# A change to a kernel

A Trainium2 kernel in Tile. Each change is traced through the code before it is run; then its result is given, and at the end why.

## The inputs

From the reference program:

~~~python
D_MODEL = 1024
BATCH = 1
SEQ = 512
DEPTH = 2
HEAD_DIM = 64
EPS = 1e-6
LRU_WIDTH = D_MODEL // 2
LRU_BLOCKS = 8
LRU_BLOCK = LRU_WIDTH // LRU_BLOCKS
LRU_CONV = 4
LRU_C = 8.0
SB_HEADS = 8
SB_WIDTH = SB_HEADS * HEAD_DIM
Q_BLOCK = 128
N_EVEN_SPLITS = 5
SWA_HEADS = D_MODEL // HEAD_DIM
SWA_KV_HEADS = 4
SWA_GROUP = SWA_HEADS // SWA_KV_HEADS
WINDOW = 128
D_FF = 2816
FFN_CONV = 3
N_EVEN = (DEPTH + 1) // 2
N_ODD = DEPTH // 2
kernel_name = "hybrid_rglru_stickbreak_swasink_convffn"
_drawn_inputs = setup_inputs
def setup_inputs(seed: int = 0) -> dict:
    key = jax.random.key(seed)
    ks = iter(jax.random.split(key, 40))
    def nrm(shape, scale):
        return jax.random.normal(next(ks), shape, jnp.float32) * scale
    d = D_MODEL
    u = jax.random.uniform(next(ks), (N_EVEN, LRU_WIDTH), jnp.float32, minval=0.9, maxval=0.999)
    a0 = u ** (1.0 / LRU_C)
    lam = jnp.log(a0) - jnp.log1p(-a0)
    return {
        "x": nrm((BATCH, SEQ, d), 1.0),
        "c": nrm((BATCH, d), 1.0),
        "ada_w": nrm((DEPTH, d, 6 * d), 0.5 * d ** -0.5),
        "ada_b": nrm((DEPTH, 6 * d), 0.02),
        "norm_mix_g": 1.0 + nrm((DEPTH, d), 0.02),
        "norm_ffn_g": 1.0 + nrm((DEPTH, d), 0.02),
        "ev_w_in": nrm((N_EVEN, d, N_EVEN_SPLITS * LRU_WIDTH), d ** -0.5),
        "ev_conv_w": nrm((N_EVEN, LRU_CONV, LRU_WIDTH), LRU_CONV ** -0.5),
        "ev_conv_b": nrm((N_EVEN, LRU_WIDTH), 0.02),
        "ev_wa": nrm((N_EVEN, LRU_BLOCKS, LRU_BLOCK, LRU_BLOCK), LRU_BLOCK ** -0.5),
        "ev_ba": nrm((N_EVEN, LRU_WIDTH), 0.02),
        "ev_wx": nrm((N_EVEN, LRU_BLOCKS, LRU_BLOCK, LRU_BLOCK), LRU_BLOCK ** -0.5),
        "ev_bx": nrm((N_EVEN, LRU_WIDTH), 0.02),
        "ev_lam": lam,
        "ev_qn_g": 1.0 + nrm((N_EVEN, HEAD_DIM), 0.02),
        "ev_kn_g": 1.0 + nrm((N_EVEN, HEAD_DIM), 0.02),
        "ev_w_out": nrm((N_EVEN, LRU_WIDTH + SB_WIDTH, d), (LRU_WIDTH + SB_WIDTH) ** -0.5),
        "od_w_in": nrm((N_ODD, d, (SWA_HEADS + 2 * SWA_KV_HEADS) * HEAD_DIM), d ** -0.5),
        "od_qn_g": 1.0 + nrm((N_ODD, HEAD_DIM), 0.02),
        "od_kn_g": 1.0 + nrm((N_ODD, HEAD_DIM), 0.02),
        "od_sinks": nrm((N_ODD, SWA_HEADS), 1.0),
        "od_w_out": nrm((N_ODD, SWA_HEADS * HEAD_DIM, d), (SWA_HEADS * HEAD_DIM) ** -0.5),
        "ffn_w_gate": nrm((DEPTH, d, D_FF), d ** -0.5),
        "ffn_w_up": nrm((DEPTH, d, D_FF), d ** -0.5),
        "ffn_conv_w": nrm((DEPTH, FFN_CONV, D_FF), FFN_CONV ** -0.5),
        "ffn_conv_b": nrm((DEPTH, D_FF), 0.02),
        "ffn_w_down": nrm((DEPTH, D_FF, d), D_FF ** -0.5),
    }
def setup_inputs(seed=0):
    import zlib
    import numpy as np
    out = dict(_drawn_inputs(seed))
    spreads = {}
    factors = {'norm_mix_g': 8.0,
     'norm_ffn_g': 6.561,
     'ev_conv_b': 3.915,
     'ev_ba': 8.0,
     'ev_bx': 8.0,
     'ev_qn_g': 8.0,
     'ev_kn_g': 8.0,
     'od_qn_g': 8.0,
     'od_kn_g': 8.0,
     'od_sinks': 64.0,
     'ffn_conv_b': 8.0}
    for name, (base, spread) in spreads.items():
        noise = np.random.default_rng([zlib.crc32(name.encode()), seed]).standard_normal(out[name].shape)
        drawn = base * np.exp(spread * noise) if base else spread * noise
        out[name] = __import__('jax').numpy.asarray(drawn.astype(out[name].dtype))
    for name, factor in factors.items():
        out[name] = (out[name] * factor).astype(out[name].dtype)
    return out
~~~

## The kernel

This version passes the check below. Parts that the changes do not touch are left out, as marked.

~~~python
from contextlib import ExitStack
import numpy as np
import concourse.bass as bass
import concourse.tile as tile
from concourse import mybir
from concourse._compat import with_exitstack
F32 = mybir.dt.float32
F32R = mybir.dt.float32r
BF16 = mybir.dt.bfloat16
AF = mybir.ActivationFunctionType
ALU = mybir.AluOpType
P = 128
S = 512
D = 1024
KC = D // P
NB = S // P
DFF = 2816
NFF = DFF // P
PLAIN = (NFF, 4)
PAIRS = [tuple(range(n, NFF, 2)) for n in PLAIN]
NWS = [4 * len(p) + 3 for p in PAIRS]
DOWN_AT = ((9, 17), (10, 18))
EPS = 1e-6
NEG = -1.0e30
_COLS = {}
# ... lines 26 to 32 stand in the diff
    _COLS[_name] = (_n, _w)
    _n += _w
NCOLS = _n
UNITS = {}
_u = 0
for _name, _w in (
    ("l0_qk", 8), ("l0_v", 4), ("l0_xr", 4), ("l0_gr", 4), ("l0_outA", 4), ("l0_outB", 4),
    ("g0", PLAIN[0]), ("u0", PLAIN[0]),
    ("l1_k", 2), ("l1_v", 2), ("l1_q", 8), ("l1_outA", 4), ("l1_outB", 4), ("g1", PLAIN[1]), ("u1", PLAIN[1]),
    ("d0", 16), ("d1", 16),
):
    UNITS[_name] = _u
    _u += _w
NUNITS = _u
# ... lines 47 to 57 stand in the diff
    wpool = ctx.enter_context(tc.tile_pool(name="wpool", bufs=4))
    work = ctx.enter_context(tc.tile_pool(name="work", bufs=2))
    pmm = ctx.enter_context(tc.tile_pool(name="pmm", bufs=4, space=bass.MemoryType.PSUM))
    paux = ctx.enter_context(tc.tile_pool(name="paux", bufs=8 - 4, space=bass.MemoryType.PSUM))
    def mm_bank(name):
        return pmm.tile([P, 512], F32, tag="mm", name=name)
    def aux_bank(name):
        return paux.tile([P, 512], F32, tag="aux", name=name)
    def bank(sel, name):
        return aux_bank(name) if sel else mm_bank(name)
    def raw_tile(name):
        return wpool.tile([P, 1024], F32, tag="raw", name=name, bufs=3)
    def pin(i):
        return tc.keep_in_program_order(i)
    c_s = const.tile([P, D], F32, name="c_s")
    col = const.tile([P, NCOLS], F32, name="col")
    x = const.tile([P, KC, S], F32, name="x")
    hpool = ctx.enter_context(tc.tile_pool(name="hpool", bufs=1))
    def h_tiles(name):
        return [hpool.tile([P, KC, S], F32R, tag=f"h{i}", name=f"{name}_{i}") for i in range(2)]
    hh, hl = h_tiles("h0")
    cs = const.tile([P, 128 + 256 + 66], F32, name="cs")
    csb = const.tile([P, 256], BF16, name="csb")
# ... lines 81 to 85 left out
    ones = const.tile([P, P], F32, name="ones")
    zero = const.tile([P, 1], F32, name="zero")
    epst = const.tile([P, 1], F32, name="epst")
    gg = const.tile([P, 2], F32, name="gg")
    s8 = const.tile([P, 8], F32, name="s8")
    nsink = const.tile([P, 16], F32, name="nsink")
    dummy = const.tile([P, 1], F32, name="dummy")
    nsh = const.tile([P, KC], F32, name="nsh")
    nc.sync.dma_start(c_s, cvec.to_broadcast([P, D]))
    V.memset(ones, 1.0 / D)
    V.memset(zero, 0.0)
    V.memset(epst, EPS)
    def head_sums(st, s, c, i=0, first=True, last=True):
        PE.matmul(st[32 * c:32 * c + 32], eblk[:, 32 - i:64 - i], s, start=first, stop=last,
                  tile_position=(0, 32 * c))
    def head_columns(dst, st, nc_, name):
        n = 32 * nc_
        msb = work.tile([P, S], F32, tag="sd", name=f"msb_{name}", bufs=1)
        V.tensor_copy(msb[:n], st[:n])
        tq = aux_bank(f"tq_{name}")
        for t in range(NB):
            PE.transpose(tq[:, t * P:t * P + n], msb[:n, t * P:(t + 1) * P], ident[:n, :n])
        tv = tq.rearrange("p (t c i) -> p t c i", t=NB, c=4)[:, :, :nc_, :dst.shape[3]]
        A.activation(dst, tv, AF.Sqrt, bias=epst)
        V.reciprocal(dst, dst)
    def head_spread(b, d, c):
        e = work.tile([P, NB, P], F32, tag="sq", name=f"e_{c}")
        ev = e.rearrange("p t (i k) -> p t i k", i=2)
        src = d[:, :, c, 0:2].unsqueeze(3).to_broadcast([P, NB, 2, 64])
        A.activation(ev, src, AF.Copy)
        for t in range(NB):
            PE.matmul(b[:, t * P:(t + 1) * P], e[:, t], ident, start=True, stop=True)
    def C(name, i=0, w=1):
        o, n = _COLS[name]
        assert i + w <= n
        return col[:, o + i:o + i + w]
    def fetch(i):
        raw = raw_tile(f"raw_{i}")
        nc.sync.dma_start(raw, wu[i])
        return raw
    def prep(i, raw=None, pin=lambda i: i, into=None):
        raw = raw or fetch(i)
        if into is None:
            into = [wpool.tile([P, 1024], F32R, tag=t, name=f"{t}_{i}") for t in ("whi", "wlo")]
        hi, lo = into
        pin(A.activation(hi, raw, AF.Copy))
        pin(V.tensor_tensor(out=lo, in0=raw, in1=hi.bitcast(F32), op=ALU.subtract))
# ... lines 133 to 140 left out
    def prefetch(ahead, pin=lambda i: i):
        while pending and len(ready) < ahead:
            key = pending.pop(0)
            ready[key] = prep(key, None, pin)
    def take(key, ahead=3, pin=lambda i: i):
        if key in spare:
            return spare.pop(key)
        prefetch(1, pin)
        r = ready.pop(key)
        prefetch(ahead, pin)
        return r
    def unit(name, i=0):
        return UNITS[name] + i
    def split(dst_hi, dst_lo, src, pin=lambda i: i):
        pin(A.activation(dst_hi, src, AF.Copy))
        pin(V.tensor_tensor(out=dst_lo, in0=src, in1=dst_hi.bitcast(F32), op=ALU.subtract))
    def copy(on_act, dst, src):
        if on_act:
            A.activation(dst, src, AF.Copy)
        else:
            V.tensor_copy(dst, src)
    def mm3(out, whi, wlo, rhi, rlo, first, last):
        PE.matmul(out, whi, rhi, start=first, stop=False)
        PE.matmul(out, whi, rlo, start=False, stop=False)
# ... lines 165 to 171 stand in the diff
        return t
    def ada_col(l, s, m, t):
# ... lines 174 to 189 stand in the diff
        g = C(("nfg" if ffn else "nmg") + str(l), m, w)
        V.scalar_tensor_tensor(
            out=gs[:, 2 * l + ffn, m:m + w], in0=ada_ap(l, 4 if ffn else 1, m, w), scalar=1.0,
            in1=g, op0=ALU.add, op1=ALU.mult)
    class Norm:
        def __init__(self, l, ffn):
            self.l, self.ffn, self.tag = l, ffn, f"{l}_{ffn}"
            self.acc = work.tile([P, S], F32, tag="acc", name=f"acc_{self.tag}", bufs=1)
            self.r = None
            self.place = None
        def square(self, m, sl, pin=lambda i: i):
            if m == 0:
                A.activation(self.acc[:, sl], x[:, 0, sl], AF.Square)
                return
            s = work.tile([P, S], F32, tag="sq", name=f"sq_{self.tag}_{m}_{sl.start}")
            pin(A.activation(s[:, sl], x[:, m, sl], AF.Square))
            V.tensor_tensor(out=self.acc[:, sl], in0=self.acc[:, sl], in1=s[:, sl], op=ALU.add)
        def rstd(self, sl, parts=None, pin=lambda i: i, b=None):
            parts = parts or [self.acc[:, sl]]
            self.b = b or aux_bank(f"ms_{self.tag}_{sl.start}")
            n = 2 * len(parts)
            for i, a_ in enumerate(parts):
                for j in range(2):
                    k = 2 * i + j
                    pin(PE.matmul(self.b[:, j:j + 1], a_[:, j * P:(j + 1) * P], ones[:, 0:1], start=k == 0, stop=k == n - 1))
            self.d = work.tile([P, 2], F32, tag="sd2", name=f"sd_{self.tag}_{sl.start}")
            pin(A.activation(self.d, self.b[:, 0:2], AF.Sqrt, bias=epst))
            pin(V.reciprocal(self.d, self.d))
        def spread(self, pin=lambda i: i):
            for j in range(2):
                pin(PE.matmul(self.b[:, 256 + j * P:256 + (j + 1) * P], self.d[:, j:j + 1].to_broadcast([P, P]), ident,
                              start=True, stop=True))
            return self.b[:, 256:512]
        def keep(self, b, sl, pin=lambda i: i):
            if self.r is None:
                self.r = work.tile([P, S], F32, tag="rstd", name=f"rstd_{self.tag}", bufs=1)
            pin(A.activation(self.r[:, sl], b, AF.Copy))
        def chunk(self, m, sl, r=None, pin=lambda i: i, between=lambda: None, then=lambda w: None):
            l, ffn = self.l, self.ffn
            if self.place is None:
                t = work.tile([P, S], F32, tag="ht", name=f"ht_{self.tag}_{m}_{sl.start}")[:, sl]
            else:
                t = self.place(m, sl)
            pin(V.scalar_tensor_tensor(out=t, in0=x[:, m, sl], scalar=gs[:, 2 * l + ffn, m:m + 1],
                                       in1=self.r[:, sl] if r is None else r, op0=ALU.mult, op1=ALU.mult))
            w = between()
            sh = ada_ap(l, 3 if ffn else 0, m)
            pin(A.activation(hh[:, m, sl], t, AF.Identity, bias=sh))
            then(w)
            pin(V.scalar_tensor_tensor(out=hl[:, m, sl], in0=t, scalar=sh, in1=hh[:, m, sl].bitcast(F32),
                                       op0=ALU.add, op1=ALU.subtract))
            return w
        def half(self, sl, pin=lambda i: i):
            with tc.high_priority():
                b = self.spread(pin)
                for m in range(KC):
                    self.chunk(m, sl, b)
        def start(self, sl, pin=lambda i: i):
            with tc.high_priority():
# ... lines 249 to 251 left out
    def proj(bank, w, sl=FULL):
        for k in range(KC):
            ws = slice(k * P, (k + 1) * P)
            mm3(bank[:, sl], w[0][:, ws], w[1][:, ws], hh[:, k, sl], hl[:, k, sl], k == 0, k == KC - 1)
    def add_x(bank, l, s, m, sl):
        V.scalar_tensor_tensor(out=x[:, m, sl], in0=bank[:, sl], scalar=ada_ap(l, s, m), in1=x[:, m, sl],
                               op0=ALU.mult, op1=ALU.add)
    keep = ctx.enter_context(tc.tile_pool(name="keep", bufs=1))
# ... lines 260 to 262 left out
    pers = lay0.enter_context(tc.tile_pool(name="l0", bufs=1))
    q2 = [pers.tile([P, 4, S], F32R, name=f"q0_{i}") for i in range(2)]
    k2 = [pers.tile([P, 4, S], F32R, name=f"k0_{i}") for i in range(2)]
    kl = [pers.tile([P, 4, S], F32R, name=f"kl0_{i}") for i in range(2)]
    xcs = pers.tile([P, 2, 2, S], F32R, tag="v", name="xcs")
    rkq = pers.tile([P, NB, 4, 4], F32, name="rkq")
    nrq = pers.tile([P, NB, 4, 4], F32, name="nrq")
    first_w = kept("first_w", [P, 2, D], F32)
    first = {}
    def load_first(s, m):
        t = first_w[s][:, m % 2]
        nc.sync.dma_start(t, adaw[0, s * 8 + m])
        first[s, m] = t
    def first_col(s, m):
        return pin(ada_col(0, s, m, first[s, m]))
    qk_raw = {}
    def fetch_qk(m):
        load_first(1, m)
        load_first(0, m)
        qk_raw[m] = fetch(pending.pop(0))
    nc.gpsimd.dma_start(col[:, :64], cols[:, :64])
    nc.gpsimd.dma_start(cs[:, 0:128], cst[:, 0:128])
    for m in range(0, KC, 2):
        nc.sync.dma_start(x[:, m:m + 2], xT[:, m:m + 2])
    fetch_qk(0)
    fetch_qk(1)
    pin(A.activation(c_s, c_s, AF.Silu))
    preload(AF.Sqrt)
    nrm = Norm(0, 0)
    ms = aux_bank("ms0")
    warm = aux_bank("warm")
    def busy(n):
        for _ in range(n):
            pin(PE.matmul(warm[:, :P], ones, ones, start=True, stop=True))
    busy(34)
    with tc.high_priority():
        acc = None
        for m in range(0, KC, 2):
            s = wpool.tile([P, 2, S], F32, tag="whi", name=f"sq0_{m}")
            pin(A.activation(s, x[:, m:m + 2], AF.Square))
            pin(V.tensor_tensor(out=s[:, 0], in0=s[:, 0], in1=s[:, 1], op=ALU.add))
            if m in (2, 4):
                pin(V.tensor_tensor(out=s[:, 0], in0=s[:, 0], in1=acc, op=ALU.add))
            acc = s[:, 0]
            if m >= 4:
                for j in range(NB):
                    pin(PE.matmul(ms[:, j:j + 1], acc[:, j * P:(j + 1) * P], ones[:, 0:1], start=m + j == 4,
                                  stop=m + j == KC - 2 + NB - 1))
                busy(m // 2 - 2)
        sd = work.tile([P, NB], F32, tag="sd2", name="sd0")
        pin(A.activation(sd, ms[:, 0:NB], AF.Sqrt, bias=epst))
        first_col(1, 0)
        make_gs(0, 0, 0, 1)
        pin(V.reciprocal(sd, sd))
        first_col(0, 0)
        rb = aux_bank("rb0")
        for j in range(NB):
            pin(PE.matmul(rb[:, j * P:(j + 1) * P], sd[:, j:j + 1].to_broadcast([P, P]), ident, start=True, stop=True))
        busy(2)
        def first_weights():
            raw = qk_raw.pop(0)
            whi, wlo = (wpool.tile([P, 1024], F32R, tag=n, name=f"{n}_0") for n in ("whi", "wlo"))
            pin(V.tensor_copy(whi, raw))
            return whi, wlo, raw
        whi, wlo, raw = nrm.chunk(0, FULL, rb, pin, first_weights, lambda w:
                                  pin(V.tensor_tensor(out=w[1], in0=w[2], in1=w[0].bitcast(F32), op=ALU.subtract)))
        nrm.keep(rb, FULL, pin)
    def rg_tile(name):
        return pers.tile([P, S], F32, tag="rg", name=name, bufs=8)
    banks = [bank(b >= 4, f"qk{b}") for b in range(8)]
    def qk(m, w):
        for b in range(8):
            ws = slice(b * P, (b + 1) * P)
            mm3(banks[b], w[0][:, ws], w[1][:, ws], hh[:, m], hl[:, m], False, m == KC - 1)
    for a_, b_ in ((whi, hh), (wlo, hh), (whi, hl)):
        for b in range(8):
            PE.matmul(banks[b], a_[:, b * P:(b + 1) * P], b_[:, 0], start=a_ is whi and b_ is hh, stop=False)
    fetch_qk(2)
    for m in range(1, KC):
# ... lines 342 to 344 left out
        w = nrm.chunk(m, FULL, None, pin, lambda: prep(unit("l0_qk", m), qk_raw.pop(m), pin))
        if m == 1:
            nc.sync.dma_start(col[:, 64:], cols[:, 64:])
            nc.sync.dma_start(cs[:, 128:], cst[:, 128:])
            nc.sync.dma_start(csb, cstb)
        if m + 2 < KC:
            fetch_qk(m + 2)
        if m == 4:
            sp = softplus_exp(nc, const, C("lam", 0, 4))
            preload(AF.Sqrt)
        qk(m, w)
    prefetch(2)
    kraw = [rg_tile(f"kraw{c}") for c in range(4)]
    qlo = keep.tile([P, 4, S], F32R, tag="y0", name="qlo")
# ... lines 359 to 363 left out
            s[b] = work.tile([P, S], F32, tag="ht" if b < 4 else "sq", name=f"sqk_{b}", bufs=2)
# ... lines 365 to 378 left out
        pin(V.scalar_tensor_tensor(out=gg[:, l:l + 1], in0=C(f"qg{l}"), scalar=0.125, in1=C(f"kg{l}"),
                                   op0=ALU.mult, op1=ALU.mult))
    head_columns(rkq, st, 4, "0")
    V.tensor_scalar(out=nrq, in0=rkq, scalar1=-1.0, scalar2=None, op0=ALU.mult)
    for c in range(4):
        b = aux_bank(f"rk{c}")
        head_spread(b, rkq, c)
        kn = work.tile([P, S], F32, tag="ht", name=f"kn_{c}")
        V.scalar_tensor_tensor(out=kn, in0=kraw[c], scalar=gg[:, 0:1], in1=b, op0=ALU.mult, op1=ALU.mult)
# ... lines 388 to 392 left out
    ada_step(ADA_STEPS[0])
    yh, yl = kept("y", [P, 4, S])
    for pair in ((0, 1), (2, 3)):
        r, ig, a, xc, bg, ge = {}, {}, {}, {}, {}, {}
        for c in pair:
            bx = mm_bank(f"xr{c}")
            proj(bx, take(unit("l0_xr", c)))
            ada_step(ADA_STEPS[1])
            xc[c] = rg_tile(f"xc{c}")
            A.activation(xc[c], bx, AF.Identity, bias=C("cb", c), scale=C("cw", 12 + c))
            for s in (1, 2, 3):
                V.scalar_tensor_tensor(out=xc[c][:, s:], in0=bx[:, :S - s], scalar=C("cw", (3 - s) * 4 + c),
                                       in1=xc[c][:, s:], op0=ALU.mult, op1=ALU.add)
        for c in pair:
# ... lines 407 to 409 left out
            nc.sync.dma_start(graw[:, :256], gate[c])
            gw = work.tile([P, 2, 256], F32R, tag="sq", name=f"gw{c}")
            gwh, gwl = gw[:, 0], gw[:, 1]
            split(gwh, gwl, graw[:, :256])
            pr, pi = aux_bank(f"pr{c}"), aux_bank(f"pi{c}")
# ... lines 415 to 418 left out
            pin(A.activation(r[c], pr, AF.Sigmoid, bias=C("ba", c)))
            pin(A.activation(ig[c], pi, AF.Sigmoid, bias=C("bx", c)))
            V.tensor_tensor(out=ig[c], in0=ig[c], in1=xc[c], op=ALU.mult)
        for c in pair:
            bg[c] = mm_bank(f"gr{c}")
            proj(bg[c], take(unit("l0_gr", c)))
            ada_step(ADA_STEPS[2])
# ... lines 426 to 429 left out
        for c in pair:
            a2 = rg_tile(f"a2{c}")
            A.activation(a2, a[c], AF.Square)
            V.scalar_tensor_tensor(out=r[c], in0=a2, scalar=1.0, in1=r[c], op0=ALU.add, op1=ALU.mult)
# ... lines 434 to 436 left out
        for c in pair:
            pin(A.activation(r[c], r[c], AF.Sqrt))
            V.tensor_tensor(out=ig[c], in0=ig[c], in1=r[c], op=ALU.mult)
            V.tensor_tensor_scan(out=a[c], data0=a[c], data1=ig[c], initial=0.0, op0=ALU.mult, op1=ALU.add)
            V.tensor_tensor(out=ge[c], in0=a[c], in1=ge[c], op=ALU.mult)
            split(yh[:, c], yl[:, c], ge[c])
    vb = [mm_bank(f"v{t}") for t in range(NB)]
    for u in range(4):
        w = take(unit("l0_v", u))
        for kk in range(2):
            k = 2 * u + kk
            sl = slice(kk * 512, (kk + 1) * 512)
            for t in range(NB):
                ts = slice(t * P, (t + 1) * P)
                mm3(vb[t], hh[:, k, ts], hl[:, k, ts], w[0][:, sl], w[1][:, sl], k == 0, k == KC - 1)
        ada_step(ADA_STEPS[3])
    wts = [hpool.tile([P, KC * S], F32, tag=f"h{i}", name=f"wt_{i}") for i in range(2)]
    slots = [wts[0][:, o:o + 1280] for o in (0, 1280, 2560)] + [wts[1][:, 2048 + o:2048 + o + 1280] for o in (0,)]
# ... lines 455 to 457 left out
    for t in range(NB):
        A.activation(v[:, t], vb[t], AF.Copy)
# ... lines 460 to 467 left out
    def att_z(h):
# ... lines 469 to 471 left out
        for i in range(NB):
# ... lines 473 to 475 left out
            PE.matmul(z[:, :n], q2[h % 2][:, c, qs], k2[h % 2][:, c, :n], start=True, stop=False)
            PE.matmul(z[:, :n], q2[h % 2][:, c, qs], kl[h % 2][:, c, :n], start=False, stop=False)
            PE.matmul(z[:, n - P:n], identb, maskb, start=False, stop=True)
# ... lines 479 to 481 left out
            V.tensor_tensor_scan(out=w[i][:, ::-1], data0=sm[:, 0:n][:, ::-1], data1=w[i][:, ::-1],
                                 initial=0.0, op0=ALU.mult, op1=ALU.add)
        state["w", h] = w
    def att_t(h):
        w = state.pop(("w", h))
        wt = slots[h % 4]
        for ji, js in enumerate(((0,), (1, 3), (2,))):
# ... lines 489 to 491 left out
            for j in js:
                for i in range(j, NB):
                    PE.transpose(tb[:, o:o + P], w[i][:, j * P:(j + 1) * P], ident)
# ... lines 495 to 497 left out
    def att_o(c):
        wt = [state.pop(("t", 2 * c + i)) for i in range(2)]
        av = mm_bank(f"av{c}")
        for j in range(NB):
            n = S - j * P
            ws = slice(toff[j], toff[j] + n)
            for i in range(2):
                h = 2 * c + i
                PE.matmul(av[i * 64:i * 64 + 64, j * P:S], v[:, j, h * 64:(h + 1) * 64], wt[i][:, ws],
                          start=j == 0, stop=j == NB - 1, tile_position=(0, i * 64))
        split(q2[0][:, c], q2[1][:, c], av)
    def out_m(w, l, m, srch, srcl, sl=FULL, mid=None):
        b = aux_bank(f"o{l}_{m}_{sl.start}")
        for k in range(4):
            ws = slice((m % 2) * 512 + k * P, (m % 2) * 512 + (k + 1) * P)
            i = mm3(b[:, sl], w[0][:, ws], w[1][:, ws], srch[:, k, sl], srcl[:, k, sl], k == 0, k == 3)
# ... lines 514 to 522 left out
    def tail(nrm, run, ms, before=lambda: None):
# ... lines 524 to 535 left out
        nrm.start(HALVES[0], pin)
        for m in ms[:cut]:
            nrm.square(m, HALVES[1], pin)
        for m in ms[cut:]:
            run(m, HALVES[1], spread if m == ms[-1] else None)
            nrm.square(m, HALVES[1], pin)
    def out_tail(l, srch, srcl, tiles, place=None):
        nrm = Norm(l, 1)
        nrm.place = place
        for u in range(2):
            if u == 1:
                prep_spare([unit(f"{n}{l}", 1) for n in ("g", "u")], tiles)
            out_unit(take(unit(f"l{l}_outB", u)), l, u, srch, srcl, FULL, nrm)
# ... lines 549 to 558 stand in the diff
            att_t(s_ - at)
        if s_ < 8:
            att_z(s_)
        if s_ == 1:
            v_steps()
# ... lines 564 to 572 stand in the diff
            ws = slice(k * P, (k + 1) * P)
            for b, w in pairs:
                mm3(b[:, sl], w[0][:, ws], w[1][:, ws], hh[:, k, sl], hl[:, k, sl], k == 0, k == KC - 1)
    def ffn(l, nrm, nxt=None, before=None, after=None, b11=None, b21=None):
        LO, HI = HALVES
        steps = PAIRS[l]
        NST, PL = len(steps), PLAIN[l]
        with tc.tile_pool(name=f"ffn{l}", bufs=2) as pool:
            G, ah, al = nc.gpsimd, {}, {}
            def act_tiles(name, shape=(P, S), dtype=F32R):
                return [pool.tile(list(shape), dtype, tag=t, name=f"{t}{name}", bufs=8 if NST else 9) for t in ("ah", "al")]
            def finish(f, bg, bu, sign):
                t = pool.tile([P, S], F32, tag="gt", name=f"gt{l}_{f}")
                A.activation(t, bg, AF.Identity, bias=C(f"fb{l}", f), scale=C(f"fw{l}", 44 + f))
                for s in (1, 2):
                    V.scalar_tensor_tensor(out=t[:, s:], in0=bg[:, :S - s], scalar=C(f"fw{l}", (2 - s) * 22 + f),
                                           in1=t[:, s:], op0=ALU.mult, op1=ALU.add)
                A.activation(t, t, AF.Silu)
                def close():
                    V.scalar_tensor_tensor(out=t, in0=bu, scalar=sign, in1=t, op0=ALU.mult, op1=ALU.mult)
# ... lines 593 to 604 left out
            rings = {"raw": (3, []), "a12": (1, []), "sw": (4, []), "adaw": (2, []), "w": (4, [])}
            class Item:
# ... lines 607 to 617 left out
                def tile(self):
                    assert self.room(), self.name
                    rings[self.tag][1].append(self)
                    bufs = rings[self.tag][0]
                    p = wpool if self.tag in ("raw", "adaw") else pool
                    self.t = p.tile([P, 1024], F32, tag=self.tag, name=f"r_{self.name}", bufs=bufs)
# ... lines 624 to 629 left out
                def sum(self):
# ... lines 631 to 634 left out
                    if self.plus is not None:
                        G.dma_start(self.t, self.plus, accum_op=ALU.add)
                    elif self.base is not None:
# ... lines 638 to 640 left out
                        G.tensor_tensor(out=self.t, in0=self.base[0].t, in1=self.base[1].t, op=ALU.add)
                        for b in self.base:
                            b.left -= 1
                def prep(self, pin=lambda i: i):
# ... lines 645 to 647 left out
                    rings["w"][1].append(Held(self))
                    n = self.width
                    hi, lo = (wpool.tile([P, 1024], F32R, tag=t, name=f"{t}_{self.name}") for t in ("whi", "wlo"))
# ... lines 651 to 659 left out
            for i in range(NST):
                b = [ws[l * NWS[0] + 4 * i + j] for j in range(4)]
# ... lines 662 to 664 left out
                s2 = Item(f"s2_{l}_{i}", None, "adaw", base=(s1, a11))
                s4 = Item(f"s4_{l}_{i}", None, "adaw", base=(s2, a12))
                blocks.append({"A": a11, "B": s3, "C": s4, "D": a22, "E": a12, "F": s1, "G": s2})
            def pair_of(t):
                return [t[:, i] for i in range(2)]
            if NST:
                n1 = pair_of(pool.tile([P, 2, 4, 256], F32R, tag="n1", name=f"n1_{l}", bufs=1))
            ks = [slice(0, 4), slice(4, 8)]
            p11, p21, p22, t4 = ([h[:, ks[k], sl] for h in (hh, hl)] for k, sl in ((0, LO), (1, LO), (1, HI), (0, HI)))
            def add_to(a, b):
                for i in range(2):
                    G.dma_start(a[i], b[i], accum_op=ALU.add)
            def split_form(dst, src, neg=False):
                for i in range(2):
                    hi, lo = (d[:, 2 * i:2 * i + 2] for d in dst)
                    pin(A.activation(hi, src[i], AF.Copy, scale=-1.0 if neg else 1.0))
                    if neg:
                        pin(V.scalar_tensor_tensor(out=lo, in0=src[i], scalar=-1.0, in1=hi.bitcast(F32),
                                                   op0=ALU.mult, op1=ALU.subtract))
# ... lines 684 to 688 left out
            def product(i, slot):
                w, b = blocks[i][slot].w, forms[slot]
                for j in range(2):
                    s = st[i].setdefault(j, {})
                    if slot == "A":
                        s["y"] = aux_bank(f"y{l}_{i}_{j}")
# ... lines 695 to 697 left out
                    for k in range(4):
                        o = j * 512 + k * P
                        m = [PE.matmul(out, w[a][:, o:o + P], b[c][:, k], start=slot in "AEF" and k + a + c == 0,
# ... lines 701 to 706 left out
                    if slot == "A":
                        s["p1"] = work.tile([P, S], F32, tag="sq", name=f"p1_{l}_{i}_{j}")
                        A.activation(s["p1"][:, LO], y[:, LO], AF.Copy)
                    elif slot == "F":
                        s["p5"] = work.tile([P, S], F32, tag="ht", name=f"p5_{l}_{i}_{j}")
                        A.activation(s["p5"][:, LO], x[:, HI], AF.Copy)
                        V.tensor_tensor(out=x[:, LO], in0=x[:, LO], in1=s["p1"][:, LO], op=ALU.add)
                    elif slot == "G":
                        V.tensor_tensor(out=x[:, HI], in0=y[:, LO], in1=s["p5"][:, LO], op=ALU.add)
                    elif slot == "B":
                        V.tensor_tensor(out=y[:, HI], in0=y[:, LO], in1=s["p5"][:, LO], op=ALU.add)
                    elif slot == "C":
                        s["close"] = finish(steps[i] + j, x, y, -1.0)
                    elif slot == "D":
                        s["close"]()
            def out_x(b, m, sl):
                add_x(b, l, 5, m, sl)
                if nxt is None:
                    nc.sync.dma_start(outT[:, m, sl], x[:, m, sl])
# ... lines 726 to 757 left out
            def job(it, run, us, done=True):
# ... lines 759 to 761 left out
                order.append((it, run, done))
            def slot(i, n):
                job(blocks[i][n], lambda w: product(i, n), 2.8)
            def plain(f):
                b = {}
                def run(n, w):
                    b[n] = bank(n == "u", f"{n}{l}_{f}")
                    proj(b[n], w)
                    if n == "u":
                        finish(f, b["g"], b["u"], 1.0)()
                        if l == 0:
                            ada_step(3)
                for n in ("g", "u"):
                    job(Item(f"{n}{l}_{f}", wu[UNITS[f"{n}{l}"] + f], "raw"), lambda w, n=n: run(n, w), 5.5)
            def downs(gi):
                for m in range(KC):
                    job(Item(f"d{l}_{gi}_{m}", wu[UNITS[f"d{l}"] + 8 * gi + m], "raw"),
                        lambda w, m=m: down(gi, m, w), 5.5)
            tails = [Item(f"dt{l}_{i}", ws[l * NWS[0] + 4 * NST + i], "raw") for i in range(3)]
# ... lines 781 to 797 left out
            if NST:
                slot(NST - 1, "C")
                slot(NST - 1, "D")
            job(tails[1], lambda w: (down_part(2, w), down_part(3, w)), 5.5)
            job(tails[2], down_rest, 5.5)
            last = [Item(f"d{l}_2_{m}", w6[l * 4 + m - 4], "raw", 768) for m in range(4, KC)]
            for m in range(4, KC if nxt is None else KC - 2):
                sls = HALVES if m == KC - 1 else (FULL,)
                job(last[m - 4], lambda w, m=m, sls=sls: down_last(m, w, sls), 4.1)
            seen = []
            for it, _, _ in order:
                if it not in seen:
                    seen.append(it)
# ... lines 811 to 813 left out
            def loads(c):
                now, full = order[c][0].at, set()
                for it in list(to_load):
                    if it.at - it.lead > now:
                        break
                    if it.t is None and (it.tag in full or not it.room()):
                        full.add(it.tag)
# ... lines 821 to 851 left out
            if NST:
                n2, t3 = (pair_of(t) for t in kept(f"forms{l}", [P, 2, 4, 256]))
                forms = {"A": p11, "B": t3, "C": p22, "D": t4, "E": p21, "F": n1, "G": n2}
                f11, f21 = twos(b11), twos(b21)
                def shift(t, ms, sign):
                    for i, m in enumerate(ms):
                        pin(A.activation(t[i // 2][:, i % 2], t[i // 2][:, i % 2], AF.Identity,
                                         bias=ada_ap(l, 3, m) if sign > 0 else nsh[:, m:m + 1], scale=sign))
# ... lines 860 to 864 left out
                def make_n2():
                    for a, b in zip(f11, b22):
                        pin(V.tensor_tensor(out=a, in0=a, in1=b, op=ALU.add))
# ... lines 868 to 877 left out
            for f in range(2):
                finish(f, early[2 * f], early[2 * f + 1], 1.0)()
                if l == 0:
                    ada_step(3)
            for c, (it, run, done) in enumerate(order):
                loads(c)
                sums(c)
                preps(c)
                it.prep()
                run(it.w)
                if done:
                    it.held.left = 0
                if c in todo:
# ... lines 891 to 903 stand in the diff
    def before_l1():
        ada_need(1, 1)
        ada_need(1, 0)
        make_gs(1, 0)
    def kv_start():
        kb = [mm_bank(f"k1_{c}") for c in range(2)]
        vb = [bank(t >= 2, f"v1_{t}") for t in range(NB)]
        kw = [take(unit("l1_k", c), 1, pin) for c in range(2)]
        vw = [take(unit("l1_v", u)) for u in range(2)]
        for sl in HALVES:
            if sl is HALVES[1]:
                nrm1.start(sl)
                nrm1.half(sl)
                prefetch(2)
            proj2(list(zip(kb, kw)), sl)
            for t in (0, 1) if sl is HALVES[0] else (2, 3):
                ts = slice(t * P, (t + 1) * P)
                for k in range(KC):
                    w, ws = vw[k // 4], slice(k % 4 * 256, (k % 4 + 1) * 256)
                    mm3(vb[t][:, :256], hh[:, k, ts], hl[:, k, ts], w[0][:, ws], w[1][:, ws], k == 0, k == KC - 1)
# ... lines 924 to 928 left out
    fx = ctx.enter_context(tc.tile_pool(name="fx", bufs=1))
    b11, b21 = (fx.tile([P, 4, 256], F32, name=n) for n in ("b11", "b21"))
    lay1 = ExitStack()
    pl = lay1.enter_context(tc.tile_pool(name="l1", bufs=1))
    q2 = [pl.tile([P, KC, S], F32R, name=f"q1_{i}") for i in range(2)]
    oh, ol = q2
    kh, kl = kept("k1", [P, 4, S])
# ... lines 936 to 938 left out
    kraw = pl.tile([P, 2, S], F32, tag="sc", name="kraw1", bufs=3)
    st = aux_bank("stk1")
    s = [work.tile([P, S], F32, tag="sq", name=f"sqk1_{c}", bufs=2) for c in range(2)]
# ... lines 942 to 944 left out
    for c in range(2):
        head_sums(st, s[c], c)
    head_columns(rk, st, 2, "k1")
    V.tensor_scalar(out=nsink, in0=C("sinks", 0, 16), scalar1=-1.0, scalar2=None, op0=ALU.mult)
    for t in range(NB):
        V.tensor_copy(v1[:, t], vb[t][:, :256])
    for c in range(2):
        b = aux_bank(f"rk1_{c}")
        head_spread(b, rk, c)
        kn = work.tile([P, S], F32, tag="ht", name=f"kn1_{c}")
        V.scalar_tensor_tensor(out=kn, in0=kraw[:, c], scalar=gg[:, 1:2], in1=b, op0=ALU.mult, op1=ALU.mult)
# ... lines 956 to 962 left out
    def swa_s(kv, n):
# ... lines 964 to 967 left out
        sb = [aux_bank(f"s{kv}_{n}_{i}") for i in range(2)]
        def sv(g):
            return sb[g % 2][:, (g // 2) * 256:(g // 2) * 256 + nk]
        for g in range(4):
            q = q2[g % 2][:, 2 * kv + g // 2, qs]
            PE.matmul(sv(g), q, kh[:, kv, k0:k0 + nk], start=True, stop=False)
            PE.matmul(sv(g), q, kl[:, kv, k0:k0 + nk], start=False, stop=True)
        sc = pl.tile([P, 4, 257], F32, tag="sc", name=f"sc{kv}_{n}", bufs=3)
        m8 = pl.tile([P, 12], F32, tag="m8", name=f"m8{kv}_{n}", bufs=3)
        ks = slice(256 - nk, 256)
        nc.gpsimd.tensor_copy(sc[:, :, 256:257], nsink[:, 4 * kv:4 * kv + 4].unsqueeze(2))
        for g in range(4):
            h = 4 * kv + g
            V.tensor_tensor_reduce(
                out=sc[:, g, ks], in0=sv(g), in1=mask1[:, ks], scale=nrq[h // 8][:, n, h // 2 % 4, h % 2:h % 2 + 1],
                scalar=nsink[:, h:h + 1], op0=ALU.add, op1=ALU.min, accum_out=m8[:, g:g + 1])
# ... lines 984 to 987 left out
        for g in range(2):
            V.tensor_scalar(out=sc[:, g, ks], in0=sc[:, g, ks], scalar1=m8[:, 8 + g:9 + g], scalar2=None, op0=ALU.mult)
        nc.gpsimd.tensor_tensor(out=sc[:, 2:4, ks], in0=sc[:, 2:4, ks],
                                in1=m8[:, 10:12].unsqueeze(2).to_broadcast([P, 2, nk]), op=ALU.mult)
        state["s", kv, n] = sc
    def swa_t(kv, n):
        sc = state.pop(("s", kv, n))
        nkb = 1 if n == 0 else 2
        pt = [pl.tile([P, S], F32, tag="pt", name=f"pt{kv}_{n}_{i}", bufs=8) for i in range(nkb)]
        for kb_ in range(nkb):
            tb = mm_bank(f"pt{kv}_{n}_{kb_}")
            o = 256 - (nkb - kb_) * P
            for g in range(4):
                PE.transpose(tb[:, g * P:(g + 1) * P], sc[:, g, o:o + P], ident)
            copy((1, 0)[kb_], pt[kb_], tb)
        state["p", kv, n] = pt
    def swa_o(pair, n):
        pt = [state.pop(("p", 2 * pair + i, n)) for i in range(2)]
        nkb = 1 if n == 0 else 2
        qs = slice(n * P, (n + 1) * P)
        ov = mm_bank(f"ov{pair}_{n}")
        for kb_ in range(nkb):
            t = n - nkb + 1 + kb_
            for i in range(2):
                vs = slice((2 * pair + i) * 64, (2 * pair + i) * 64 + 64)
                PE.matmul(ov[i * 64:i * 64 + 64], v1[:, t, vs], pt[i][kb_], start=kb_ == 0, stop=kb_ == nkb - 1,
                          tile_position=(0, i * 64))
        cs_ = slice(4 * pair, 4 * pair + 4)
        split(oh[:, cs_, qs], ol[:, cs_, qs], ov.rearrange("p (g q) -> p g q", g=4))
    stq = {}
    def q_proj(c):
        half, cc = c // 4, c % 4
        if cc == 0:
# ... lines 1021 to 1038 stand in the diff
    for c in range(4):
        q_proj(c)
    ada_need(1, 2)
    steps = [(2 * pair + i, n) for pair in range(2) for n in range(NB) for i in range(2)]
    DT, DO = 2, 3
    for i in range(16 + DO):
        if i > DO and (i - DO) % 2:
            swa_o(steps[i - DO][0] // 2, steps[i - DO][1])
        if DT <= i < 16 + DT:
            swa_t(*steps[i - DT])
        if i < 16:
            swa_s(*steps[i])
        if i in L1_Q_STEPS:
# ... lines 1052 to 1055 left out
    ada_need(1, 3)
    ada_need(1, 4)
    make_gs(1, 1)
    V.tensor_scalar(out=nsh, in0=ada_ap(1, 3, 0, KC), scalar1=-1.0, scalar2=None, op0=ALU.mult)
# ... lines 1060 to 1077 left out
def softplus_exp(nc, pool, lam):
    V, A = nc.vector, nc.scalar
    t = pool.tile([P, 5, 4], F32, name="sp_t")
    m, e, d = (t[:, i] for i in range(3))
    V.tensor_scalar(out=m, in0=lam, scalar1=-1.0, scalar2=0.0, op0=ALU.mult, op1=ALU.max)
    V.tensor_scalar(out=d, in0=lam, scalar1=0.0, scalar2=2.0, op0=ALU.min, op1=ALU.mult)
    V.tensor_tensor(out=d, in0=d, in1=lam, op=ALU.subtract)
    A.activation(e, d, AF.Exp)
    return t
def softplus8(nc, t, out):
    V = nc.vector
    m, z, d, z2, s = (t[:, i] for i in range(5))
    V.tensor_scalar(out=d, in0=z, scalar1=2.0, scalar2=None, op0=ALU.add)
    V.reciprocal(d, d)
    V.tensor_tensor(out=z, in0=z, in1=d, op=ALU.mult)
    V.tensor_tensor(out=z2, in0=z, in1=z, op=ALU.mult)
    V.tensor_scalar(out=s, in0=z2, scalar1=1.0 / 17.0, scalar2=None, op0=ALU.mult)
    for k in (15, 13, 11, 9, 7, 5, 3):
        V.scalar_tensor_tensor(out=s, in0=s, scalar=1.0 / k, in1=z2, op0=ALU.add, op1=ALU.mult)
    V.scalar_tensor_tensor(out=s, in0=s, scalar=1.0, in1=z, op0=ALU.add, op1=ALU.mult)
    V.scalar_tensor_tensor(out=s, in0=s, scalar=2.0, in1=m, op0=ALU.mult, op1=ALU.add)
    V.tensor_scalar(out=out[:, 0:4], in0=s, scalar1=8.0, scalar2=None, op0=ALU.mult)
    V.tensor_scalar(out=out[:, 4:8], in0=s, scalar1=-8.0, scalar2=None, op0=ALU.mult)
def _layout(i):
    f = {k: np.asarray(v) for k, v in i.items()}
# ... lines 1103 to 1109 stand in the diff
        "qg1": np.tile(f["od_qn_g"][0], 2)[:, None], "kg1": np.tile(f["od_kn_g"][0], 2)[:, None],
        "sinks": np.broadcast_to(f["od_sinks"][0][None, :], (P, 16)),
    }
    for l in range(2):
        parts[f"ada_b{l}"] = colmat(f["ada_b"][l])
        parts[f"nmg{l}"] = colmat(f["norm_mix_g"][l])
        parts[f"nfg{l}"] = colmat(f["norm_ffn_g"][l])
        parts[f"fw{l}"] = colmat(f["ffn_conv_w"][l].reshape(-1))
        parts[f"fb{l}"] = colmat(f["ffn_conv_b"][l])
# ... lines 1119 to 1124 stand in the diff
    def pairs(w):
        b = mblocks(w)
        return b.reshape(b.shape[0] // 2, 2, P, -1).transpose(0, 2, 1, 3).reshape(b.shape[0] // 2, P, -1)
    def kmajor(w, per):
        k, n = w.shape
        return w.reshape(k // P // per, per, P, n).transpose(0, 2, 1, 3).reshape(k // P // per, P, per * n)
    ev = f["ev_w_in"][0]
    od = f["od_w_in"][0]
    gate = np.zeros((4, P, 2, P), np.float32)
    for q, n in ((0, "ev_wa"), (1, "ev_wx")):
        for b in range(8):
            o = (b % 2) * 64
            gate[b // 2, o:o + 64, q, o:o + 64] = f[n][0, b]
# ... lines 1138 to 1143 left out
    ws, w6 = [], []
    rows = f["od_w_out"][0].reshape(2, 2, 4, 64, D).transpose(0, 2, 1, 3, 4).reshape(D, D)
    u["l1_outA"], u["l1_outB"] = pairs(rows[0:512]), pairs(rows[512:1024])
    for l in range(2):
# ... lines 1148 to 1150 left out
        for i in PAIRS[l]:
            for m in (g, up):
                b = m[i:i + 2].reshape(2, P, 2, 512).transpose(2, 1, 0, 3).reshape(2, P, 1024)
                ws += [b[0:1], b[1:2]]
        u[f"d{l}"] = np.concatenate([mblocks(wd[:8 * P]), mblocks(wd[8 * P:16 * P])])
        b = mblocks(wd[16 * P:])
        for m in (0, 2):
            ws.append(np.concatenate([b[m, :, :512], b[m + 1, :, :512]], axis=1)[None])
        ws.append(np.concatenate([b[m, :, 512:] for m in range(4)], axis=1)[None])
        w6.append(b[4:])
    wu = np.concatenate([u[n] for n in UNITS], axis=0)
    assert wu.shape == (NUNITS, P, 1024)
    ws, w6 = np.concatenate(ws, axis=0), np.concatenate(w6, axis=0)
    import ml_dtypes
    i_ = np.arange(P)
    cst = np.zeros((P, 450), np.float32)
    cst[:, 0:128] = np.eye(P)
    cst[0:64, 128 + 32] = 1.0 / 64
    cst[64:128, 128 + 33] = 1.0 / 64
# ... lines 1170 to 1176 stand in the diff
    nc = _bacc.Bacc("TRN2", target_bir_lowering=False, num_devices=1, dynamic_dma_scratch_size=4096)
    arrays, args = {}, []
    for name, a in _layout(inputs).items():
        a = np.ascontiguousarray(a)
        arrays[name] = a
        args.append(nc.dram_tensor(name, a.shape, mybir.dt.from_np(a.dtype), kind="ExternalInput").ap())
    args.append(nc.dram_tensor("outT", (P, KC, S), F32, kind="ExternalOutput").ap())
    with tile.TileContext(nc) as tc:
        trunk(tc, *args)
    r = _run(nc, [arrays], core_ids=[0])
    o = np.asarray(r.results[0]["outT"])
    return np.ascontiguousarray(o.transpose(2, 1, 0).reshape(1, S, D))
~~~

## The check

Each version is built for the chip and then run in the instruction-level simulator with its race detector on. The run must end, and the outputs must be finite and agree with the reference within bounds. A version can fail by a data race, a semaphore race, a deadlock, NaN or inf, wrong values, a read of memory that it has not written, or a refusal by the build. The simulator fills memory that was never written with NaN and refuses most reads of bytes that still belong to an earlier tile. Tile gives a tile its slot at its first write; tiles of one tag take their slots in the order in which the code first writes them, while other ready work may be reordered; a deadlock over slots is found when the kernel is built. The race detector takes semaphore waits and drains, with what follows from them, as order. Queue order serves between TensorE's matmuls and transposes, except in the row-tile case below; on another engine it does not order a compute instruction's write after an earlier compute instruction's read, whatever the distance. It also counts as data races, when nothing orders them, two engines on one PSUM bank and 32-partition quadrant, reads included; two matmuls from different row tiles of one tiling mode into one bank and quadrant; and two Pool instructions in which different Q7 cores both read or both write the same 16 partitions, the cores being counted from each operand's start partition. A wait on an engine's compute instruction covers its earlier compute instructions. Most reads of SBUF or PSUM bytes last written under another tensor's name are refused, padding included.

## Change 1, to the kernel above

~~~diff
--- before.py
+++ after.py
@@ -26,7 +26,7 @@
 _n = 0
 for _name, _w in (
     ("ada_b0", 48), ("nmg0", 8), ("pad", 8), ("ada_b1", 48), ("nmg1", 8), ("nfg0", 8), ("nfg1", 8),
-    ("lam", 4), ("cw", 16), ("cb", 4), ("ba", 4), ("bx", 4),
+    ("lam", 4), ("c", 8), ("cw", 16), ("cb", 4), ("ba", 4), ("bx", 4),
     ("qg0", 1), ("kg0", 1), ("qg1", 1), ("kg1", 1),
     ("fw0", 66), ("fw1", 66), ("fb0", 22), ("fb1", 22), ("sinks", 16),
 ):
@@ -47,11 +47,11 @@
 L0_OUT_STEPS = (5, 6, 8, 9)
 L1_Q_STEPS = (1, 3, 5, 7)
 L1_OUT_STEPS = (11, 13, 15, 17)
-ADA_STEPS = (0, 1, 2, 1, 1)
+ADA_STEPS = (0, 1, 1, 1)
 FULL = slice(0, S)
 HALVES = (slice(0, S // 2), slice(S // 2, S))
 @with_exitstack
-def trunk(ctx, tc, xT, cvec, cols, adaw, wu, ws, w6, gate, cst, cstb, outT):
+def trunk(ctx, tc, xT, cvec, cols, adaw, adap, wu, ws, w6, gate, cst, cstb, outT):
     nc = tc.nc
     V, A, PE = nc.vector, nc.scalar, nc.tensor
     const = ctx.enter_context(tc.tile_pool(name="const", bufs=1))
@@ -165,7 +165,8 @@
         return PE.matmul(out, wlo, rhi, start=False, stop=last)
     ada = const.tile([P, 2, 48], F32, name="ada")
     gs = const.tile([P, 4, KC], F32, name="gs")
-    ada_q = [(l, s, m) for l in range(2) for s in (1, 0, 2, 4, 3, 5) for m in range(8)][16:]
+    ada_q = [(l, s, m) for l in range(2) for s in ((2, 5), (1, 0, 2, 4, 3, 5))[l] for m in range(8)]
+    ada_fly = []
     def ada_load(l, s, m):
         t = wpool.tile([P, 1024], F32, tag="adaw", name=f"adaw_{l}_{s}_{m}", bufs=2)
         nc.sync.dma_start(t, adaw[l, s * 8 + m])
@@ -174,16 +175,49 @@
         return V.tensor_tensor_reduce(
             out=t, in0=t, in1=c_s, scale=1.0, scalar=C(f"ada_b{l}", s * 8 + m),
             op0=ALU.mult, op1=ALU.add, accum_out=ada[:, l, s * 8 + m:s * 8 + m + 1])
+    def ada_land():
+        q, t = ada_fly.pop(0)
+        with tc.high_priority(offset=-100):
+            pin(ada_col(*q, t))
     def ada_step(n=1):
         for _ in range(n):
             if ada_q:
+                if len(ada_fly) == 2:
+                    ada_land()
                 q = ada_q.pop(0)
-                t = ada_load(*q)
-                with tc.high_priority(offset=-100):
-                    pin(ada_col(*q, t))
+                ada_fly.append((q, ada_load(*q)))
     def ada_need(l, s):
         while any(q[0] == l and q[1] == s for q in ada_q):
             ada_step()
+        while any(q[0] == l and q[1] == s for q, _ in ada_fly):
+            ada_land()
+    cmat = const.tile([P, KC, 32], F32, name="cmat")
+    ada_pe = [(s, h, j) for s in (4, 3) for h in range(2) for j in range(4)]
+    ada_pe_fly, ada_pe_bank = [], {}
+    def ada_pe_step(n=2):
+        for (s, h, j), t in ada_pe_fly:
+            if j == 0:
+                ada_pe_bank[0] = aux_bank(f"adab_{s}_{h}")
+            b = ada_pe_bank[0]
+            for i in range(2):
+                q = 2 * j + i
+                g = 32 * (q % 4)
+                PE.matmul(b[g:g + 32], cmat[:, q], t[:, i * 512:(i + 1) * 512], start=q < 4, stop=q >= 4,
+                          tile_position=(0, g))
+            if j == 3:
+                sb = work.tile([P, S], F32, tag="sd", name=f"adas_{s}_{h}", bufs=1)
+                A.activation(sb, b, AF.Copy)
+                for i in range(4):
+                    PE.matmul(b[:, i:i + 1], sb[:, i * P:(i + 1) * P], ones[:, 0:1], start=True, stop=True)
+                V.scalar_tensor_tensor(out=ada_ap(0, s, 4 * h, 4), in0=b[:, 0:4], scalar=float(D),
+                                       in1=C("ada_b0", s * 8 + 4 * h, 4), op0=ALU.mult, op1=ALU.add)
+        ada_pe_fly.clear()
+        for _ in range(n):
+            if ada_pe:
+                s, h, j = ada_pe.pop(0)
+                t = wpool.tile([P, 1024], F32, tag="adaw", name=f"adap_{s}_{h}_{j}", bufs=2)
+                nc.sync.dma_start(t, adap[(s - 3) * 8 + h * 4 + j])
+                ada_pe_fly.append(((s, h, j), t))
     def ada_ap(l, s, m, w=1):
         return ada[:, l, s * 8 + m:s * 8 + m + w]
     def make_gs(l, ffn, m=0, w=KC):
@@ -549,10 +583,13 @@
         ws = [take(unit(f"l{l}_outB", u), 1 if u < 3 else 2) for u in (2, 3)]
         tail(nrm, lambda m, sl, mid=None: out_m(ws[m // 2 - 2], l, m, srch, srcl, sl, mid), (4, 5, 6, 7))
         return nrm
+    ada_need(0, 2)
+    while ada_fly:
+        ada_land()
+    V.memset(cmat, 0.0)
+    A.activation(cmat[:, :, 0], C("c", 0, 8), AF.Silu)
     at, ao = 2, 3
     for s_ in range(8 + ao):
-        if s_ == 2:
-            ada_need(0, 2)
         if s_ > ao and (s_ - ao) % 2:
             att_o((s_ - ao) // 2)
         if at <= s_ < 8 + at:
@@ -564,9 +601,7 @@
         if s_ in L0_OUT_STEPS:
             u = L0_OUT_STEPS.index(s_)
             out_unit(take(unit("l0_outA", u)), 0, u, yh, yl)
-        ada_step(ADA_STEPS[4])
-    ada_need(0, 3)
-    ada_need(0, 4)
+        ada_pe_step()
     make_gs(0, 1)
     def proj2(pairs, sl):
         for k in range(KC):
@@ -891,13 +926,15 @@
                     todo[c]()
                 if l == 0 and c == 4:
                     ada_need(0, 5)
+                if l == 0 and not ada_q and ada_fly:
+                    ada_land()
             if nxt is None:
                 return None
             pending.extend(unit_order(1))
             prep_spare([unit("l1_v", u) for u in range(2)], kept("spare1", [P, 2, 1024]))
             for it in last[2:]:
                 it.prep()
-            prefetch(1)
+            prefetch(2)
             tail(nxt, lambda m, sl, mid=None: down_last(m, last[m - 4].w, (sl,), mid), (KC - 2, KC - 1), before)
             return after()
     nrm1 = Norm(1, 0)
@@ -1021,18 +1058,16 @@
             stq[0] = aux_bank(f"stq1_{half}")
         b = mm_bank(f"q1_{c}")
         proj(b, take(unit("l1_q", c)))
-        s = work.tile([P, S], F32, tag="sq", name=f"sqq1_{c}", bufs=2)
+        s = work.tile([P, S], F32, tag="sq" if cc < 2 else "ht", name=f"sqq1_{c}", bufs=2)
         A.activation(s, b, AF.Square)
         for i in range(2):
             rows, other = slice(i * 64, i * 64 + 64), slice(64 - i * 64, 128 - i * 64)
             split(q2[i][rows, c], q2[i][other, c], b[rows])
-        if c % 2 == 0:
-            stq[1] = s
-            return
-        head_sums(stq[0], stq[1], cc - 1)
-        head_sums(stq[0], s, cc)
+        stq[1 + cc] = s
         if cc < 3:
             return
+        for i in range(4):
+            head_sums(stq[0], stq[1 + i], i)
         hs = nrq[half]
         head_columns(hs, stq[0], 4, f"q1_{half}")
         V.tensor_scalar(out=hs, in0=hs, scalar1=-1.0, scalar2=None, op0=ALU.mult)
@@ -1103,7 +1138,7 @@
     def colmat(v):
         return np.ascontiguousarray(v.reshape(-1, P).T)
     parts = {
-        "pad": np.zeros((P, 8), np.float32),
+        "pad": np.zeros((P, 8), np.float32), "c": colmat(f["c"][0]),
         "cw": colmat(f["ev_conv_w"][0].reshape(-1)), "cb": colmat(f["ev_conv_b"][0]),
         "ba": colmat(f["ev_ba"][0]), "bx": colmat(f["ev_bx"][0]), "lam": colmat(f["ev_lam"][0]),
         "qg0": np.tile(f["ev_qn_g"][0], 2)[:, None], "kg0": np.tile(f["ev_kn_g"][0], 2)[:, None],
@@ -1119,6 +1154,7 @@
     cols = np.concatenate([parts[n] for n in _COLS], axis=1).astype(np.float32)
     xT = np.ascontiguousarray(f["x"][0].T.reshape(KC, P, S).transpose(1, 0, 2))
     adaw = np.ascontiguousarray(f["ada_w"].transpose(0, 2, 1).reshape(2, 48, P, D))
+    adap = np.ascontiguousarray(f["ada_w"][0][:, 3 * D:5 * D].reshape(4, 2, P, 4, 512).transpose(3, 0, 2, 1, 4).reshape(16, P, 1024))
     def mblocks(w):
         k, n = w.shape
         return w.reshape(k // P, P, n // P, P).transpose(2, 1, 0, 3).reshape(n // P, P, k)
@@ -1170,7 +1206,7 @@
     cst[:, 194:322] = np.where(i_[None, :] > i_[:, None], 0.0, NEG)
     cst[:, 322:450] = np.where(i_[None, :] <= i_[:, None], 0.0, NEG)
     cstb = np.concatenate([np.eye(P), np.where(i_[None, :] < i_[:, None], 0.0, NEG)], axis=1).astype(ml_dtypes.bfloat16)
-    return {"xT": xT, "cvec": f["c"].reshape(1, D), "cols": cols, "adaw": adaw, "wu": wu, "ws": ws, "w6": w6, "gate": gate.reshape(4, P, 256), "cst": cst, "cstb": cstb}
+    return {"xT": xT, "cvec": f["c"].reshape(1, D), "cols": cols, "adaw": adaw, "adap": adap, "wu": wu, "ws": ws, "w6": w6, "gate": gate.reshape(4, P, 256), "cst": cst, "cstb": cstb}
 def kernel(**inputs):
     import concourse.bacc as _bacc
     from concourse.bass_utils import run_bass_kernel_spmd as _run
~~~

### Trace

1. The hunks in order.
 - Column table: `("c", 8)` after `lam`. `ADA_STEPS` shrinks to four entries. `trunk` gains `adap`.
 - `ada_q` loses (0,4) and (0,3). Loads go into `ada_fly`, landed later (tag `adaw`, 2 slots).
 - New `cmat` [P,8,32] and `ada_pe_step`: column-tiled matmuls into an aux bank, an `sd` copy, and a write to `ada`.
 - Attention loop: `ada_need(0, 2)` and a drain move ahead of it, `ada_pe_step()` runs per trip, and the needs for (0,3) and (0,4) go.
 - FFN: an extra `ada_land` per job; `prefetch(1)` becomes `prefetch(2)`.
 - `q_proj`: four square tiles over tags `sq` and `ht`, with sums made at `cc == 3`.
 - Host: `"c"` part, `adap` array, and its entry in the returned dict.

2. Columns. Does the split load still deliver what is read early? `col[:, :64]` covers 48+8+8, unchanged. `c` sits at or above 64 and arrives with `col[:, 64:]` at m == 1, long before the `Silu` into `cmat`. `parts` has `"c"`, and `concatenate` follows `_COLS`. The dict order adaw, adap, wu matches the `trunk` signature. Nothing is shifted wrongly.

3. `adap` indexing. The slice is (1024, 2048), reshaped (4,2,P,4,512): row = j·256 + i·128 + p, column = blk·512 + n. Transposed to (blk, j, p, i, n), it gives 16 blocks, block number blk·4 + j. The kernel reads `(s - 3) * 8 + h * 4 + j`, so blk = 2(s−3)+h: s=4, h=1, j=3 gives 15, the last. Within t, half i holds rows of chunk q = 2j+i. `cmat[:, q]` column 0 is silu(c[q·128+p]), since `colmat` puts chunk q in column q. The product is right.

4. The bank. Is every byte written before `A.activation(sb, b, AF.Copy)` reads it? j=0 writes quadrants 0 and 1, j=1 quadrants 2 and 3, all with start and 512 columns; j=2 and 3 add q=4..7 into the same quadrants without start. The Trainium skill says `first_mm` clears bits over the bank times the quadrants written, so a start in quadrant 1 leaves quadrant 0's partial sum alone. Every tile has row position 0 with K=128, so no two row tiles meet. All 128 partitions are finite: row 0 of each quadrant holds data, and the others hold zero from the memset.

5. The fold. `sb` [P,128] transposed against `ones[:, 0:1]` sums the partitions times 1/1024; `scalar=float(D)` restores it, and the bias `C("ada_b0", s*8+4h, 4)` matches `ada_ap(0, s, 4h, 4)`. The matmuls overwrite `b[:, 0:4]` after ScalarE reads b; the same tile carries that dependency, and the matmuls also need `sb`. The Vector op takes one PSUM input and one SBUF input, which is legal.

6. Trip count. 16 entries, two per trip: trip 0 only loads (4,0,0) and (4,0,1); trip 1 multiplies those and loads j=2,3; trip 2 closes s=4, h=0. Trip 7 loads the last pair, trip 8 multiplies it and closes s=3, h=1; trips 9 and 10 do nothing. The loop has 11 trips, so `make_gs(0, 1)` finds s=4 and the later norm finds s=3.

7. Slots in the loop. Does holding one aux bank across a trip starve the others? The bank opens at an odd trip and closes at the next. Three aux slots remain for the output banks, which `add_x` frees. The old `q_proj` held `stq[0]` across many `swa_s` calls taking two aux banks each, which shows a held bank does not block a fourth successor by rotation. Some of `att_z` and `att_t` is left out, so the exact simultaneous need there cannot be read. For `adaw`, the drain empties `ada_fly` first, and each trip issues matmuls before new loads, so two slots suffice. `sd` has no other printed user in the loop.

8. The queue. `ada_q` holds 16 + 48 = 64. Before attention: 0 + 4 + 4 + 4 = 12 steps, so all of (0,2) and four of (0,5) are popped, and `while ada_fly` lands them. In FFN 0, `PAIRS[0]` is empty, so 22 plain steps ask 66 for the 52 left; `ada_need(0, 5)` at c == 4 lands the rest of (0,5) before the down projections. Could a landing be left over when layer 1's Items use `adaw`? The queue empties near the eighteenth plain step; each later job then lands one, and many down jobs follow. `ada_need(1, …)` lands too. In `ada_step`, the land of the oldest precedes the load that takes its slot, so no load waits on a later instruction.

9. `prefetch(2)`. `whi` has four slots: `last[2]`, `last[3]`, then k0 and k1. The fourth needs only earlier jobs released, all emitted by then. The following q0 preparation in `kv_start` needs a `last` tile freed by `tail`, written earlier in the code. That same fifth request existed before, one call later. No cycle is seen.

10. `q_proj`. Squares for cc 0,1 take `sq` and cc 2,3 take `ht`, two slots each, held until cc == 3. Does another user come between? For the second half, trips 1 to 7 run printed `swa_s`, `swa_t` and `swa_o`, which use `sc`, `m8`, `pt` and banks; the output units start at 11. `head_sums(stq[0], stq[1 + i], i)` keeps quadrants 0..3 with cc order. `stq[0]` is now first written at cc == 3, which only shortens its hold. A few lines of these functions are left out.

11. Space. Growth is 1024 + 32 bytes per partition. Printed layer 0: const about 25600, h 32768, wpool 53248, work about 14400, l0 about 74240, keep 16384, near 216640 before growth, against 224 KiB less 4096 scratch = 225280. About 7.5 KiB stays on the printed lines.

12. `cmat` order. The VectorE memset and ScalarE write to one tile are ordered by overlap tracking, and the strided [P,8] output steps within a partition. TensorE reads follow both.

13. Weighing: no certain fault was met. The riskiest new access is the accumulation bank left open over two trips; it closes on `start=q < 4, stop=q >= 4` with one quadrant per q % 4. The residue is slot pressure in lines left out. The forecast is that the version passes.

Verdict before the run: it passes the check (chance of passing: 83 in 100).

### Result

The version passed the check. It also gave the right result on a Trainium2 chip.

## Why change 1 passed

A near version deadlocked:

~~~text
DeadlockException: Deadlock detected!
Tile adap_4_0_0_1274 (needed by I-1275, InstDMACopy from kernel.py::219) is waiting for a slot of tag 'adaw' of pool 'wpool' (bufs=2); all of that tag's slots are held by adaw_0_5_2_1191, adaw_0_5_3_1224.
Tile raw_27_1934 (needed by I-1935, InstDMACopy from kernel.py::124) is waiting for a slot of tag 'raw' of pool 'wpool' (bufs=3); all of that tag's slots are held by raw_24_1685, raw_25_1821, raw_26_1882.
Tile whi_24_1687 (needed by I-1689, InstActivation from kernel.py::131) is waiting for a slot of tag 'whi' of pool 'wpool' (bufs=4); all of that tag's slots are held by whi_20_1129, whi_21_1162, whi_22_1195, whi_23_1582.
[cut]
~~~

From that version to this one:

~~~diff
--- before.py
+++ after.py
@@ -585,4 +585,6 @@
         return nrm
     ada_need(0, 2)
+    while ada_fly:
+        ada_land()
     V.memset(cmat, 0.0)
     A.activation(cmat[:, :, 0], C("c", 0, 8), AF.Silu)
@@ -925,4 +927,6 @@
                 if l == 0 and c == 4:
                     ada_need(0, 5)
+                if l == 0 and not ada_q and ada_fly:
+                    ada_land()
             if nxt is None:
                 return None
~~~

The easiest place to break was the two-slot tag `adaw`. `ada_step` now loads a tile and leaves its reader, `ada_col`, to a later `ada_land()`. Twelve steps run before attention (0, 4, 4 and 4), popping all of (0,2) and (0,5,0) to (0,5,3). `ada_need(0, 2)` lands only until no (0,2) entry is in flight, so (0,5,2) and (0,5,3) stay in `ada_fly` holding both slots. `ada_pe_step` then loads `adap_4_0_0` under the same tag, while no `ada_land` runs before layer 0's FFN.

The near version's message shows exactly this: `adap_4_0_0_1274` waits for `adaw`, held by `adaw_0_5_2_1191` and `adaw_0_5_3_1224`. The passing version's `while ada_fly: ada_land()` before the loop emits the two reads, so both slots free.

The added `if l == 0 and not ada_q and ada_fly` empties the last flights after the queue runs out. Otherwise nothing would emit their `ada_col`; the printed lines of the message show an `adaw` wait only at `adap_4_0_0`.

The deciding rule, a slot frees only after its tile's readers, comes from the Tile rules and the message; here `pin` also keeps those readers, `ada_col`, in program order, behind work of layer 0's FFN that needs the `adap` tiles.

The trace in hindsight. The forecast was right. Step 8 decided it, with step 7: twelve pops, four of (0,5) taken, and `while ada_fly` landing the two still in flight before `ada_pe_step` loads; the near version's holders (0,5,2) and (0,5,3) confirm the count. Step 7's "`sd` has no other printed user in the loop" stands. Step 7 on aux banks, step 9's "No cycle is seen" and step 11's total, "near 216640", rest partly on left-out lines; the pass settles that slots and space suffice for the build. Step 7 leans on the old `stq[0]` hold as precedent, which is weaker than a count. Two details of steps 8 and 9 are false, without effect on the forecast. In step 8, `ada_need(0, 5)` lands nothing: the six steps of the first two `finish` calls in FFN 0 have already popped and landed the last four of (0,5). In step 9, the fifth request is not moved: with `prefetch(1)` or `prefetch(2)` it comes in the `take` of k1, and only the request for k1 comes earlier.

To carry over. When a change separates a tile's load from its reader, count which tiles are still unread when another loop first writes that tag, and check that their readers come earlier in the code.
